# A change to a kernel

A Trainium2 kernel in Tile. Each change is traced through the code before it is run; then its result is given, and at the end why.

## The inputs

From the reference program:

~~~python
D_MODEL = 1024
BATCH = 1
SEQ = 512
DEPTH = 2
N_A = DEPTH // 2
N_B = DEPTH - N_A
HG_HEADS = 8
HG_EXPAND = 128
HG_FDIM = HG_HEADS * HG_EXPAND
HG_HEAD_V = D_MODEL // HG_HEADS
HG_CHUNK = 64
DA_HEADS = 8
DA_HEAD_DIM = D_MODEL // (2 * DA_HEADS)
DA_V_DIM = 2 * DA_HEAD_DIM
DA_QDIM = DA_HEADS * 2 * DA_HEAD_DIM
DA_VDIM_TOTAL = DA_HEADS * DA_V_DIM
Q_BLOCK = 128
REL_BUCKETS = 32
REL_MAX_DIST = 128
D_FF = 2816
CONV_W = 3
EPS = 1e-6
kernel_name = 'yoco_hgrn2_diffattn_convffn'
_drawn_inputs = setup_inputs
def setup_inputs(seed: int = 0) -> dict:
    key = jax.random.key(seed)
    ks = jax.random.split(key, 22)
    def nrm(k, shape, scale):
        return jax.random.normal(k, shape, jnp.float32) * scale
    def gain(k, shape):
        return 1.0 + nrm(k, shape, 0.02)
    D = D_MODEL
    return {
        'x': nrm(ks[0], (BATCH, SEQ, D), 1.0),
        'a_w_in': nrm(ks[1], (N_A, D, 3 * HG_FDIM + HG_HEADS * HG_HEAD_V), D ** -0.5),
        'a_w_out': nrm(ks[2], (N_A, HG_HEADS * HG_HEAD_V, D), (HG_HEADS * HG_HEAD_V) ** -0.5),
        'a_gnorm': gain(ks[3], (N_A, HG_HEADS * HG_HEAD_V)),
        'a_lb_logits': nrm(ks[4], (N_A + 1, HG_FDIM), 0.5),
        'b_w_q': nrm(ks[5], (N_B, D, DA_QDIM), D ** -0.5),
        'b_w_o': nrm(ks[6], (N_B, DA_VDIM_TOTAL, D), DA_VDIM_TOTAL ** -0.5),
        'b_lam_q1': nrm(ks[7], (N_B, DA_HEAD_DIM), 0.1),
        'b_lam_k1': nrm(ks[8], (N_B, DA_HEAD_DIM), 0.1),
        'b_lam_q2': nrm(ks[9], (N_B, DA_HEAD_DIM), 0.1),
        'b_lam_k2': nrm(ks[10], (N_B, DA_HEAD_DIM), 0.1),
        'b_subln': gain(ks[11], (N_B, DA_V_DIM)),
        'kv_norm': gain(ks[12], (D,)),
        'kv_w': nrm(ks[13], (D, DA_QDIM + DA_VDIM_TOTAL), D ** -0.5),
        'rel_table': nrm(ks[14], (REL_BUCKETS, DA_HEADS), 0.5),
        'norm_mix': gain(ks[15], (DEPTH, D)),
        'norm_ffn': gain(ks[16], (DEPTH, D)),
        'ffn_w_up': nrm(ks[17], (DEPTH, D, 2 * D_FF), D ** -0.5),
        'ffn_conv_w': nrm(ks[18], (DEPTH, CONV_W, 2 * D_FF), CONV_W ** -0.5),
        'ffn_conv_b': nrm(ks[19], (DEPTH, 2 * D_FF), 0.02),
        'ffn_w_down': nrm(ks[20], (DEPTH, D_FF, D), D_FF ** -0.5),
        'final_norm': gain(ks[21], (D,)),
    }
def setup_inputs(seed=0):
    import zlib
    import numpy as np
    out = dict(_drawn_inputs(seed))
    spreads = {}
    factors = {'a_gnorm': 4.178,
     'b_lam_k1': 24.272,
     'b_lam_q2': 21.912,
     'b_lam_k2': 33.955,
     'b_subln': 24.53,
     'kv_norm': 4.083,
     'norm_ffn': 2.907,
     'final_norm': 7.537,
     'b_lam_q1': 8.0,
     'ffn_conv_b': 2.777}
    for name, (base, spread) in spreads.items():
        noise = np.random.default_rng([zlib.crc32(name.encode()), seed]).standard_normal(out[name].shape)
        drawn = base * np.exp(spread * noise) if base else spread * noise
        out[name] = __import__('jax').numpy.asarray(drawn.astype(out[name].dtype))
    for name, factor in factors.items():
        out[name] = (out[name] * factor).astype(out[name].dtype)
    return out
~~~

## The kernel

This version passes the check below. Parts that the changes do not touch are left out, as marked.

~~~python
import math
from collections import deque
from contextlib import ExitStack
import numpy as np
import concourse.bass as bass
import concourse.tile as tile
from concourse import mybir
from concourse._compat import with_exitstack
F32 = mybir.dt.float32
F32R = mybir.dt.float32r
I32 = mybir.dt.int32
AF = mybir.ActivationFunctionType
ALU = mybir.AluOpType
AX = mybir.AxisListType
PSUM = bass.MemoryType.PSUM
P = 128
T = 512
D = 1024
KD = D // P
NH = 8
DFF = 2816
KF = DFF // P
EPS = 1e-6
KB, QB = 6, 3
ORDERED = {mybir.EngineType.PE, mybir.EngineType.DVE, mybir.EngineType.Activation, mybir.EngineType.Pool}
U0, U1, U2, U3 = 8, 2, 3, 1
class Trunk:
    def __init__(self, tc, a, o):
        self.tc, self.nc, self.a, self.o = tc, tc.nc, a, o
    def enter(self, ctx):
        tc = self.tc
        self.cp = ctx.enter_context(tc.tile_pool(name="const", bufs=1))
        self.wp = ctx.enter_context(tc.tile_pool(name="weights", bufs=3))
        self.xp = ctx.enter_context(tc.tile_pool(name="xsplit", bufs=2 * KD))
        self.sp = ctx.enter_context(tc.tile_pool(name="small", bufs=2))
        self.dp = ctx.enter_context(tc.tile_pool(name="scratch", bufs=1, space=bass.MemoryType.DRAM))
    def const(self, shape, name, src=None, dt=F32):
        t = self.cp.tile(shape, dt, tag=name, name=name)
        if src is not None:
            self.nc.sync.dma_start(t, src)
        return t
    def split(self, x, hi, lo, gain=None):
        nc = self.nc
        if gain is None:
            i = nc.scalar.copy(hi, x)
            j = nc.vector.tensor_tensor(lo, x, hi.bitcast(F32), ALU.subtract)
        else:
            i = nc.scalar.activation(hi, x, AF.Identity, scale=gain)
            j = nc.vector.scalar_tensor_tensor(lo, x, gain, hi.bitcast(F32), ALU.mult, ALU.subtract)
        self.last = (i.ins, j.ins)
    def x_split(self, n, g, pool=None):
        pool = pool or self.xp
        g = None if g is None else self.gain(g, n)
        hi = pool.tile([P, T], F32R, tag="xs", name=f"xh{n}", bufs=2 * KD)
        lo = pool.tile([P, T], F32R, tag="xs", name=f"xl{n}", bufs=2 * KD)
        self.split(self.x[n], hi, lo, g)
        return hi, lo
    def stage(self, src, width=1024, gain=None, k0=0, cols=P):
        st = self.wp.tile([P, 1024], F32, tag="wst", name="wst", bufs=3)
        self.nc.sync.dma_start(st[:, :width], src)
        if gain is not None:
            n = width // cols
            w = st[:, :width].rearrange("p (k c) -> p k c", k=n)
            g = self.gains[:, gain, k0:k0 + n].unsqueeze(2).broadcast_to([P, n, cols])
            self.nc.gpsimd.tensor_tensor(w, w, g, ALU.mult)
        return st
    def weight_tiles(self):
        return (self.wp.tile([P, 1024], F32R, tag="whi", name="whi"),
                self.wp.tile([P, 1024], F32R, tag="wlo", name="wlo"))
    def weight_split(self, st, width=1024):
        hi, lo = self.weight_tiles()
        self.split(st[:, :width], hi[:, :width], lo[:, :width])
        return hi, lo
    def weights(self, src, width=1024):
        return self.weight_split(self.stage(src, width), width)
    def mm3(self, out, s, m, start, stop):
        mm = self.nc.tensor.matmul
        mm(out, s[0], m[0], start=start, stop=False)
        mm(out, s[0], m[1], start=False, stop=False)
        mm(out, s[1], m[0], start=False, stop=stop)
    def banks(self, ctx, name, **tags):
        self.ps = ctx.enter_context(self.tc.tile_pool(name=f"ps_{name}", bufs=1, space=PSUM, reuse_waits="tile"))
        self.tags = tags
    def bank(self, tag="mm"):
        n, size = self.tags[tag]
        return self.ps.tile([P, size * T], F32, tag=tag, name=tag, bufs=n)
    def proj(self, ps, w, xs, ks, first=0, last=KD - 1):
        hi, lo = w[0], w[1]
        for k in ks:
            j = k - w[2] if len(w) > 2 else k
            c = slice(j * P, (j + 1) * P)
            self.mm3(ps, (hi[:, c], lo[:, c]), xs[k], k == first, k == last)
    def proj_first(self, items, xs, last, between=()):
        for n, (ps, w) in enumerate(items):
            self.proj(ps, w, xs, range(last))
            if n < len(between):
                between[n]()
        for ps, w in items:
            self.proj(ps, w, xs, [last])
    def norm_steps(self, acc, name, tag):
        got = []
        return (lambda: got.append(self.sums(acc, tag)),
                lambda: got.append(self.rstd(got[0], name, tag))), got
    def sq_add(self, acc, x, first):
        nc = self.nc
        if first:
            nc.scalar.activation(acc, x, AF.Square)
        else:
            sq = self.sp.tile([P, T], F32, tag="sq", name="sq", bufs=2)
            nc.scalar.activation(sq, x, AF.Square)
            nc.vector.tensor_tensor(acc, acc, sq, ALU.add)
    def rsqrt_steps(self, out, ms, n):
        v, sp = self.nc.vector, self.sp
        def tmp(dt=F32):
            return sp.tile([P, 4], dt, tag="rs", name="rs", bufs=18)[:, :n]
        i = tmp(I32)
        steps = [lambda: v.tensor_scalar(i, ms.bitcast(I32), -0.5, float(0x5F3759DF), ALU.mult, ALU.add)]
        def newton(r, rn):
            t, u = tmp(), tmp()
            return [lambda: v.scalar_tensor_tensor(t, r, -0.5, ms, ALU.mult, ALU.mult),
                    lambda: v.tensor_tensor(u, t, r, ALU.mult),
                    lambda: v.scalar_tensor_tensor(rn, u, 1.5, r, ALU.add, ALU.mult)]
# ... lines 123 to 128 left out
    def rsqrt(self, out, ms, n):
        for step in self.rsqrt_steps(out, ms, n):
            step()
    def sums(self, acc, tag, chunks=range(4)):
        ss = self.bank(tag)
        for c in chunks:
            self.nc.tensor.matmul(ss[:, c:c + 1], acc[:, c * P:(c + 1) * P], self.ones[:, 0:1], start=True, stop=True)
        return ss
    def rstd(self, ss, name, tag, n=D):
        nc, sp = self.nc, self.sp
        ms = sp.tile([P, 4], F32, tag="rms", name=f"rms_{name}")
        nc.vector.tensor_scalar(ms, ss[:, 0:4], 1.0 / n, EPS, ALU.mult, ALU.add)
        rc = sp.tile([P, 4], F32, tag="rcol", name=f"rcol_{name}")
        self.rsqrt(rc, ms, 4)
        dg = sp.tile([P, 4, P], F32, tag="rdiag", name=f"rdiag_{name}", bufs=1)
# ... lines 144 to 147 left out
        rb = sp.tile([P, T], F32, tag="rbc", name=f"rbc_{name}")
        nc.scalar.copy(rb, rb_ps)
        return rb, rc
    def setup(self):
        nc, a = self.nc, self.a
        nc.scalar.preload_act_table_set("sigmoid_and_others")
        self.gains = self.cp.tile([P, 7, KD], F32, tag="gains", name="gains")
        nc.scalar.dma_start(self.gains, a["gains"])
        self.x = [self.const([P, T], f"x{n}") for n in range(KD)]
        self.ones = self.const([P, P], "ones")
        nc.gpsimd.memset(self.ones, 1.0)
    def setup_rest(self):
        nc, a = self.nc, self.a
        pk = self.cp.tile([P, 497], F32, tag="pack", name="pack")
        nc.scalar.dma_start(pk, a["pack"])
        self.ident = pk[:, 0:128]
        self.lbl = pk[:, 128:144].rearrange("p (r h) -> p r h", r=2)
        self.cw = pk[:, 144:408].rearrange("p (l i n) -> p l i n", l=2, i=3)
        self.cb = pk[:, 408:496].rearrange("p (l n) -> p l n", l=2)
        self.subg = pk[:, 496:497]
        self.mask = self.cp.tile([P, 144], I32, tag="mask", name="mask")
        nc.scalar.dma_start(self.mask, a["c_mask"])
    def gain(self, which, n):
        return self.gains[:, which, n:n + 1]
    def hgrn(self, start, xs, acc, on_tile):
        tc, nc, a, sp = self.tc, self.nc, self.a, self.sp
        v, s = nc.vector, nc.scalar
        with ExitStack() as ctx:
            hp = ctx.enter_context(tc.tile_pool(name="hgrn", bufs=1))
# ... lines 177 to 187 left out
            dl = hp.tile([P, NH], F32, tag="dl", name="dl")
            v.tensor_tensor(dl, self.lbl[:, 0], self.lbl[:, 1], ALU.subtract)
            lb = hp.tile([P, NH], F32, tag="lb", name="lb")
            om = hp.tile([P, NH], F32, tag="om", name="om")
            s.activation(lb, dl, AF.Sigmoid)
            s.activation(om, dl, AF.Sigmoid, scale=-1.0)
            scd = [hp.tile([P, 4, P], F32, tag=f"scd{i}", name=f"scd{i}") for i in range(2)]
            sd = [hp.tile([P, 4, 32], F32, tag=f"sd{i}", name=f"sd{i}") for i in range(2)]
            for t in scd + sd:
                nc.gpsimd.memset(t, 0.0)
            oacc = hp.tile([P, T], F32, tag="oacc", name="oacc")
            ys = [(hp.tile([P, T], F32R, tag=f"yh{h}", name=f"yh{h}"),
                   hp.tile([P, T], F32R, tag=f"yl{h}", name=f"yl{h}")) for h in range(NH)]
            def big(tag, name, bufs):
                return hp.tile([P, T], F32, tag=tag, name=name, bufs=bufs)
            def project(n):
                w = self.weights(a["w_fqg"][n])
                ps = self.bank("mm")
                self.proj(ps, w, xs, range(KD))
                return ps
            def values(qt):
                ws = [self.weights(a["w_i"][qt, hf]) for hf in range(2)]
                vt = hp.tile([P, 4, 256], F32, tag="vt", name="vt", bufs=2)
# ... lines 211 to 220 left out
            def prep(h, f_ps, q_ps):
# ... lines 222 to 227 left out
                F = big("F", "F", 1)
# ... lines 229 to 235 left out
                r1 = hp.tile([P, 10, P], F32, tag="r1", name="r1", bufs=2)
# ... lines 237 to 244 left out
                suf = hp.tile([P, 2, P], F32, tag="suf", name="suf")
                tot = hp.tile([P, P], F32, tag="tot", name="tot")
# ... lines 247 to 250 left out
                kv_, k4v = by4(ks[1]), by4(k4)
                s.copy(k4v[:, 3], kv_[:, 3])
                v.tensor_tensor(k4v[:, 2], kv_[:, 2], F4[:, 3], ALU.mult)
                v.tensor_tensor(k4v[:, 0:2], kv_[:, 0:2], suf, ALU.mult)
                ks[4] = k4
                r2 = hp.tile([P, 7, 32, 4], F32, tag="r2", name="r2", bufs=1)
# ... lines 257 to 264 left out
                su2 = hp.tile([P, 2, 32], F32, tag="su2", name="su2")
                tot16 = hp.tile([P, 32], F32, tag="tot16", name="tot16")
# ... lines 267 to 270 left out
                k16 = big("K", "k16", KB)
                s.copy(by16(k16)[:, 3], by16(k4)[:, 3])
                v.tensor_tensor(by16(k16)[:, 2], by16(k4)[:, 2], bc4(t4[:, 3]), ALU.mult)
                v.tensor_tensor(by16(k16)[:, 0:2], by16(k4)[:, 0:2], bc4(su2), ALU.mult)
                ks[16] = k16
                qs = {16: big("Q", "q16", QB)}
                q16v = by16(qs[16])
                s.copy(q16v[:, 0], r2[:, 0])
                for i_, ty in ((1, 1), (2, 4), (3, 6)):
                    v.tensor_tensor(q16v[:, i_], r2[:, ty], bc4(t4[:, 0]), ALU.mult)
                b, tt = 16, tot16
                while b < 128:
# ... lines 283 to 286 left out
                    qn, kn = big("Q", f"q{2 * b}", QB), big("K", f"k{2 * b}", KB)
                    s.copy(half(qn)[:, 0], half(qs[b])[:, 0])
                    v.tensor_tensor(half(qn)[:, 1], half(qs[b])[:, 1], bcb(tv[:, 0]), ALU.mult)
                    s.copy(half(kn)[:, 1], half(ks[b])[:, 1])
                    v.tensor_tensor(half(kn)[:, 0], half(ks[b])[:, 0], bcb(tv[:, 1]), ALU.mult)
                    tn = hp.tile([P, n], F32, tag=f"tot{2 * b}", name=f"tot{2 * b}")
# ... lines 293 to 296 left out
            def intra(h, vt, r1, r2, qs, ks, tt):
                mm = nc.tensor.matmul
                pa = self.bank("at")
                for bk in range(16):
                    c, g = bk // 4, bk % 4
                    st = slice(32 * bk, 32 * bk + 32)
                    row = slice(32 * g, 32 * g + 32)
                    mm(pa[row, c * P:c * P + 80], ks[1][:, st], r1[:, :, 8 * bk:8 * bk + 8],
                       start=True, stop=True, tile_position=(0, 32 * g))
                    mm(pa[row, c * P + 80:c * P + 128], ks[4][:, st], r2[:, 1:7, 2 * bk:2 * bk + 2, :],
                       start=True, stop=True, tile_position=(0, 32 * g))
                pb = self.bank("at")
# ... lines 309 to 325 left out
                kt = hp.tile([P, 3 * P], F32, tag="kt", name="kt")
                s.copy(kt, pk[:, 0:3 * P])
                pv = self.bank("at")
                for c in range(3):
                    mm(ch(pv, c), ch(kt, c), vh(c), start=True, stop=True)
                S = hp.tile([P, 3, P], F32, tag="S", name="S")
                s.copy(S[:, 0], ch(pv, 0))
                for c in (1, 2):
                    v.scalar_tensor_tensor(S[:, c], S[:, c - 1], tt[:, c:c + 1], ch(pv, c), ALU.mult, ALU.add)
# ... lines 335 to 343 left out
                def put(dst, m, src):
                    m = m.unsqueeze(1).broadcast_to([P, 4] + list(m.shape)[1:])
                    v.copy_predicated(dst, m, src)
# ... lines 347 to 356 left out
                for g in range(4):
                    row = slice(32 * g, 32 * g + 32)
                    s.copy(sct[row, :, 32 * g:32 * g + 32], sdt[row])
                for g in range(2):
                    row = slice(64 * g, 64 * g + 32)
                    s.copy(sct[row, :, 64 * g + 32:64 * g + 64],
                           pb[row, 64:192].rearrange("p (c o) -> p c o", c=4))
                s.copy(sct[0:64, :, 64:128], pb[0:64, 192:448].rearrange("p (c o) -> p c o", c=4))
                po = self.bank("at")
                for j in range(4):
# ... lines 367 to 370 left out
            def gate(h, g_ps):
                ge, sg = big("tmp", "ge", 4), big("tmp", "sg", 4)
                v.tensor_tensor(ge, g_ps, rb, ALU.mult)
                s.activation(sg, ge, AF.Sigmoid)
                gg = big("gg", "gg", 2)
                v.tensor_tensor(gg, ge, sg, ALU.mult)
                return gg
            def keep(h, po):
                o = big("o", "o", 2)
                self.sq_add(oacc, po, h == 0)
                s.copy(o, po)
                return o
            def readout(h, o, gg):
                y = big("tmp", "y", 4)
                v.scalar_tensor_tensor(y, o, self.gain(6, h), gg, ALU.mult, ALU.mult)
                self.split(y, *ys[h])
# ... lines 387 to 402 left out
            readout(NH - 1, o[NH - 1], gg[1])
            steps, got = self.norm_steps(oacc, "o", "at")
            self.residual(a["w_ao"], ys, KD, on_tile, lambda: got[1][0], True, between=steps,
                          extra=[self.bank("at") for _ in range(2)])
    def residual(self, w_src, ys, kt, on_tile, rb=None, late=False, extra=(), between=(), final=None):
        v = self.nc.vector
        def finish(n, ps):
            if rb is not None:
                t = self.sp.tile([P, T], F32, tag="res", name="res", bufs=1)
                v.tensor_tensor(t, ps, rb(), ALU.mult)
                v.tensor_tensor(self.x[n], self.x[n], t, ALU.add)
            else:
                v.tensor_tensor(self.x[n], self.x[n], ps, ALU.add)
            on_tile(n)
        n0 = 0
        if late:
            n0 = 3
            banks = (list(extra) + [self.bank() for _ in range(n0)])[:n0]
            items = [(banks[n], self.weights(w_src[n])) for n in range(n0)]
            self.proj_first(items, ys, kt - 1, between)
            for n in range(n0):
                finish(n, items[n][0])
        for n in range(n0, KD):
            if final is not None and n == KD - 1:
                self.last_tile(w_src[n], ys, kt, *final)
                break
# ... lines 429 to 434 left out
    def last_tile(self, w_src, ys, kt, acc, out):
        nc, v, sp = self.nc, self.nc.vector, self.sp
        ws = []
        for k0 in range(0, kt, 8):
            wd = min(8, kt - k0)
            ws.append(self.weights(w_src[:, k0 * P:(k0 + wd) * P], wd * P))
        x = self.x[KD - 1]
        def product(ps, half, ks):
            t = slice(half * 256, half * 256 + 256)
            for k in ks:
                hi, lo = ws[k // 8]
                c = slice(k % 8 * P, k % 8 * P + P)
                self.mm3(ps[:, :256], (hi[:, c], lo[:, c]), (ys[k][0][:, t], ys[k][1][:, t]), k == 0, k == kt - 1)
        def squares(ps, half):
            t = slice(half * 256, half * 256 + 256)
            v.tensor_tensor(x[:, t], x[:, t], ps[:, :256], ALU.add)
            sq = sp.tile([P, T], F32, tag="sq", name="sq", bufs=2)
            nc.scalar.activation(sq[:, t], x[:, t], AF.Square)
            v.tensor_tensor(acc[:, t], acc[:, t], sq[:, t], ALU.add)
        def factor(half):
            ss = self.sums(acc, "mm", (2 * half, 2 * half + 1))
            ms = sp.tile([P, 4], F32, tag="rms", name="rms_fin")
            v.tensor_scalar(ms[:, :2], ss[:, 2 * half:2 * half + 2], 1.0 / D, EPS, ALU.mult, ALU.add)
            rc = sp.tile([P, 4], F32, tag="rcol", name="rcol_fin")
            self.rsqrt(rc[:, :2], ms[:, :2], 2)
            dg = sp.tile([P, 4, P], F32, tag="rdiag", name="rdiag_fin", bufs=1)
            for c in range(2):
                v.tensor_scalar(dg[:, c], self.ident, rc[:, c:c + 1], None, ALU.mult)
            return dg
        def finish(half, dg):
            t = slice(half * 256, half * 256 + 256)
            rb_ps = self.bank()
            nc.tensor.matmul(rb_ps[:, :256], self.ones, dg[:, 0:2].rearrange("p c t -> p (c t)"), start=True, stop=True)
            rb = sp.tile([P, T], F32, tag="rbc", name="rbc_fin")
            nc.scalar.copy(rb[:, :256], rb_ps[:, :256])
            for n0 in range(0, KD, 2):
                y = self.xp.tile([P, 2, 256], F32, tag="xs", name="fin", bufs=2 * KD)
                for n in (n0, n0 + 1):
                    if n in (3, 6):
                        g = self.xp.tile([P, T], F32, tag="xs", name="fing", bufs=2 * KD)
                        nc.scalar.activation(g[:, :256], self.x[n][:, t], AF.Identity, scale=self.gain(5, n))
                        nc.gpsimd.tensor_tensor(y[:, n - n0], g[:, :256], rb[:, :256], ALU.mult)
                    else:
                        v.scalar_tensor_tensor(y[:, n - n0], self.x[n][:, t], self.gain(5, n), rb_ps[:, :256],
                                               ALU.mult, ALU.mult)
                (nc.sync if n0 % 4 else nc.scalar).dma_start(
                    out[n0:n0 + 2, :, t].rearrange("n p t -> p n t"), y)
        first, second = self.bank(), self.bank()
        product(first, 0, range(kt))
        squares(first, 0)
        product(second, 1, range(8))
        dg = factor(0)
# ... lines 487 to 490 left out
    def ffn(self, layer, xs, acc, on_tile, final=None):
        tc, nc, a = self.tc, self.nc, self.a
        v, s = nc.vector, nc.scalar
        with ExitStack() as ctx:
            fp = ctx.enter_context(tc.tile_pool(name=f"ffn{layer}", bufs=1, reuse_waits="tile"))
            self.banks(ctx, f"ffn{layer}", mm=(8, 1))
            us = [fp.tile([P, T + 2], F32, tag=f"u{i}", name=f"u{i}") for i in range(3)]
            for u in us:
                nc.gpsimd.memset(u[:, 0:2], 0.0)
            hid = [(fp.tile([P, T], F32R, tag=f"hh{j}", name=f"hh{j}"),
                    fp.tile([P, T], F32R, tag=f"hl{j}", name=f"hl{j}")) for j in range(KF)]
            count = 0
            def conv(ps, n):
                nonlocal count
                u = us[count % 3]
                count += 1
                w = lambda i: self.cw[:, layer, i, n:n + 1]
                v.tensor_tensor(u[:, 2:], ps, rb, ALU.mult)
                c = fp.tile([P, T], F32, tag="c", name="c", bufs=3)
                s.activation(c, u[:, 2:], AF.Identity, bias=self.cb[:, layer, n:n + 1], scale=w(2))
                v.scalar_tensor_tensor(c, u[:, 1:T + 1], w(1), c, ALU.mult, ALU.add)
                v.scalar_tensor_tensor(c, u[:, 0:T], w(0), c, ALU.mult, ALU.add)
                return c
            def pair(j, pg, pv):
                cg = conv(pg, j)
                s.activation(cg, cg, AF.Silu)
                cv = conv(pv, KF + j)
                v.tensor_tensor(cv, cv, cg, ALU.mult)
                self.split(cv, *hid[j])
            up = a["w_up"][layer]
            first = [(self.bank("mm"), self.weights(up[n])) for n in range(3)]
            steps, got = self.norm_steps(acc, f"f{layer}", "mm")
            self.proj_first(first, xs, KD - 1, steps)
            rb = got[1][0]
            ps3 = self.bank("mm")
            self.proj(ps3, self.weights(up[3]), xs, range(KD))
            pair(0, first[0][0], first[1][0])
            pair(1, first[2][0], ps3)
            for j in range(2, KF):
                pp = []
                for n in (2 * j, 2 * j + 1):
                    ps = self.bank("mm")
                    self.proj(ps, self.weights(up[n]), xs, range(KD))
                    pp.append(ps)
                pair(j, *pp)
            self.residual(a["w_down"][layer], hid, KF, on_tile, final=final)
    def bias_vector(self):
        nc, a = self.nc, self.a
        tab = self.sp.tile([P, T], F32, tag="sq", name="btab", bufs=2)
        nc.scalar.dma_start(tab[0:32, 0:NH + 384], a["rel"])
        u = self.sp.tile([P, T], F32, tag="sq", name="bvec", bufs=2)
        nc.scalar.dma_start(u[0:NH, 0:384], a["c_neg"])
        ps = self.bank("at")
        nc.tensor.matmul(ps[:NH, :384], tab[0:32, 0:NH], tab[0:32, NH:NH + 384], start=True, stop=True)
        nc.vector.tensor_tensor(u[0:NH, 0:384], u[0:NH, 0:384], ps[:NH, :384], ALU.add)
        self.bdram = self.dp.tile([NH, 384], F32, tag="bdram", name="bdram")
        nc.sync.dma_start(self.bdram, u[0:NH, 0:384])
    def attention(self, xkv, acc, on_tile):
# ... lines 549 to 551 left out
        with ExitStack() as ctx:
            ap = ctx.enter_context(tc.tile_pool(name="attn", bufs=2, reuse_waits="tile"))
            self.banks(ctx, "attn", mm=(2, 1), sc=(4, 1), tp=(1, 1), po=(1, 1))
            anti = ap.tile([P, P], F32, tag="anti", name="anti", bufs=1)
            nc.sync.dma_start(anti, a["c_anti"])
            def minus_lambda():
                lm = ap.tile([64, 4], F32, tag="lm", name="lm", bufs=1)
                nc.sync.dma_start(lm, a["lam"])
                pr = ap.tile([64, 2], F32, tag="lmp", name="lmp", bufs=1)
                v.tensor_tensor(pr, lm[:, 0:4:2], lm[:, 1:4:2], ALU.mult)
                pl = self.bank("tp")
                mm(pl[:, 0:2], self.ones[0:64, :], pr, start=True, stop=True)
                e = ap.tile([P, 2], F32, tag="lme", name="lme", bufs=1)
                s.activation(e, pl[:, 0:2], AF.Exp)
                d = ap.tile([P, 1], F32, tag="lmd", name="lmd", bufs=1)
                v.tensor_tensor(d, e[:, 1:2], e[:, 0:1], ALU.subtract)
                lam = ap.tile([P, 1], F32, tag="lam", name="lam", bufs=1)
                v.tensor_scalar(lam, d, -LAMBDA_INIT, None, ALU.add)
                return lam
            nbs = {}
            def bias(h0):
                nb = nbs[h0 // 2] = ap.tile([P, 2, T], F32, tag="nb", name="nb")
                nc.gpsimd.memset(nb[:, :, 0:256], 0.0)
                hk = ap.tile([P, 2, 256], F32, tag="hk", name="hk", bufs=1)
                for i in range(2):
                    row = self.bdram[h0 + i, 0:256]
                    nc.sync.dma_start(hk[:, i], bass.AP(row.tensor, row.offset, [[1, P], [1, 256]]))
                def spread():
                    pb = self.bank("tp")
                    mm(pb, anti, hk.rearrange("p i x -> p (i x)"), start=True, stop=True)
                    s.copy(nb[:, :, 256:T], pb.rearrange("p (i x) -> p i x", i=2))
                return spread
            class Load:
                def __init__(me, src, gain=None, width=1024, k0=0, cols=P):
                    me.src, me.gain, me.width, me.k0, me.cols = src, gain, width, k0, cols
                def stage(me):
                    me.st = self.stage(me.src, me.width, me.gain, me.k0, me.cols)
                def divide(me):
                    me.w = self.weight_split(me.st, me.width)
            half = KD // 2
            def out_load(n, k0):
                return Load(a["w_o"][n, :, k0 * P:(k0 + half) * P], width=half * P)
            K = [[Load(a["w_kq"][2 * h], 2)] for h in range(NH)]
            Q = [[Load(a["w_kq"][2 * h + 1], 3)] for h in range(NH)]
            V = [[Load(a["w_v"][p, hf], 2, 1024, 4 * hf, 256) for hf in range(2)] for p in range(NH // 2)]
            O = [[out_load(n, k0) for n in range(KD)] for k0 in (0, half)]
            order = [*K[0], *Q[0], *K[1], *V[0], *Q[1]]
            for p in range(1, NH // 2):
                order += [*K[2 * p], *Q[2 * p], *K[2 * p + 1], *Q[2 * p + 1], *V[p]]
            order += O[0] + O[1]
            staged, ready, live, todo = deque(), deque(), [], deque(order)
            def stage_next(most=3):
                while todo and len(staged) < most:
                    staged.append(todo.popleft())
                    staged[-1].stage()
            def split_next():
                if staged and len(live) + len(ready) < 3:
                    ready.append(staged.popleft())
                    ready[-1].divide()
            def take(load):
                assert ready and ready[0] is load
                live.append(ready.popleft())
                return load.w
            for n in range(3):
                stage_next(1)
                split_next()
            stage_next(2)
            first = [(self.bank("sc"), take(w[0])) for w in (K[0], Q[0])]
            steps, got = self.norm_steps(acc, "n1", "sc")
            self.proj_first(first, xkv, KD - 1, steps)
            live.clear()
            rb, rc = got[1]
            rbq = ap.tile([P, T], F32, tag="rbq", name="rbq", bufs=1)
            v.tensor_scalar(rbq, rb, -0.125, None, ALU.mult)
            ys = [(ap.tile([P, T], F32R, tag=f"yh{h}", name=f"yh{h}", bufs=1),
                   ap.tile([P, T], F32R, tag=f"yl{h}", name=f"yl{h}", bufs=1)) for h in range(NH)]
            lam = minus_lambda()
            bias(0)()
            side, chain = deque(), deque()
            def some(most=1):
                for queue, most in ((side, most), (chain, 3)):
                    for _ in range(min(most, len(queue))):
                        queue.popleft()()
            lower, upper = slice(0, 64), slice(64, 128)
            parts = ((lower, upper), (upper, lower))
            qs, ks, vs = {}, {}, {}
            def evac(ps, by):
                t = ap.tile([P, T], F32, tag="kq", name="kq")
                v.tensor_tensor(t, ps, by, ALU.mult)
                return t
            def queries(h, ps):
                q = evac(ps, rbq)
                t = qs[h] = ap.tile([P, 2, T], F32R, tag="qs", name="qs")
                for c, (own, other) in enumerate(parts):
                    side.append(lambda c=c, own=own: s.copy(t[own, c], q[own]))
                for c, (own, other) in enumerate(parts):
                    side.append(lambda c=c, own=own, other=other:
                                v.tensor_tensor(t[other, c], q[own], t[own, c].bitcast(F32), ALU.subtract))
            def keys(h, ps):
                k = evac(ps, rb)
                hi = ap.tile([P, 2, T], F32R, tag="kh", name="kh")
                lo = ap.tile([P, T], F32R, tag="kl", name="kl")
                ks[h] = hi, lo
                def high(c, own, other):
                    s.copy(hi[own, c], k[own])
                    if h:
                        nc.gpsimd.tensor_copy(hi[other, c], k[own])
                    else:
                        s.copy(hi[other, c], k[own])
                for c, (own, other) in enumerate(parts):
                    side.append(lambda c=c, own=own, other=other: high(c, own, other))
                for c, (own, other) in enumerate(parts):
                    side.append(lambda c=c, own=own:
                                v.tensor_tensor(lo[own], k[own], hi[own, c].bitcast(F32), ALU.subtract))
            def product(load, done):
                ps, (hi, lo) = self.bank(), take(load)
                for k in range(KD):
                    c = slice(k * P, (k + 1) * P)
                    self.mm3(ps, (hi[:, c], lo[:, c]), xkv[k], k == 0, k == KD - 1)
                    if k == KD - 1:
                        live.remove(load)
                        done(ps)
                    yield k
            def values(p, js):
                if js[0] == 0:
                    for load in V[p]:
                        take(load)
                    vs[p] = ap.tile([P, 4, 256], F32, tag="vt", name="vt")
                for j in js:
                    ps = self.bank()
                    tk = slice(j * P, (j + 1) * P)
                    for k in range(KD):
                        hi, lo = V[p][k // 4].w
                        c = slice((k % 4) * 256, (k % 4) * 256 + 256)
                        self.mm3(ps[:, :256], (xkv[k][0][:, tk], xkv[k][1][:, tk]), (hi[:, c], lo[:, c]),
                                 k == 0, k == KD - 1)
                        if k == KD - 1:
                            s.activation(vs[p][:, j], ps[:, :256], AF.Identity, scale=rc[:, j:j + 1])
                            if j == 3:
                                for load in V[p]:
                                    live.remove(load)
                        if k % 2:
                            yield 4 * (j % 2) + k // 2
            def add(n, ps):
                v.tensor_tensor(self.x[n], self.x[n], ps, ALU.add)
            def out_product(n):
                load = O[0][n]
                ps, w = self.bank(), take(load)
                for k in range(half):
                    self.proj(ps, w, ys, [k], 0, half - 1)
                    if k == half - 1:
                        live.remove(load)
                        add(n, ps)
                    yield k
            late = []
            def late_product(n):
                load = O[1][n]
                late.append((n, self.bank("sc" if n < 2 else "mm"), take(load) + (half,), load))
                for k in range(half, KD - 1):
                    self.proj(late[-1][1], late[-1][2], ys, [k], half, KD - 1)
                    yield k - half
            def pair(p):
                yield from product(K[2 * p][0], lambda ps: keys(2 * p, ps))
                yield from product(Q[2 * p][0], lambda ps: queries(2 * p, ps))
                yield from product(K[2 * p + 1][0], lambda ps: keys(2 * p + 1, ps))
                yield from product(Q[2 * p + 1][0], lambda ps: queries(2 * p + 1, ps))
                yield from values(p, range(4))
            def products():
                yield from product(K[1][0], lambda ps: keys(1, ps))
                yield from values(0, (0, 1))
                yield from product(Q[1][0], lambda ps: queries(1, ps))
                yield from values(0, (2, 3))
                for p in range(1, NH // 2):
                    yield from pair(p)
                for n in range(KD):
                    yield from out_product(n)
                for n in range(3):
                    yield from late_product(n)
            work = products()
            def units(n, most=1):
                for _ in range(n):
                    k = next(work, None)
                    if k is None:
                        return
                    if k in (1, 2):
                        stage_next()
                    some(most)
            blocks, heads = {}, {}
            def scores(b):
                h, i = divmod(b, 4)
                if i == 0:
                    heads[h] = [ap.tile([P, 2, 4], F32, tag="sums", name="sums"),
                                ap.tile([P, 4], F32, tag="r0", name="r0"),
                                ap.tile([P, 4], F32, tag="oms", name="oms")]
                n = (i + 1) * P
                oi = slice(i * P, n)
                sc = [self.bank("sc")[:, :n] for c in range(2)]
                st = ap.tile([P, 2], F32, tag="stat", name="stat", bufs=4)
                pt = ap.tile([P, 2, T], F32, tag="p", name="p")
                for c in range(2):
                    row = slice(64 * c, 64 * c + 64)
                    mm(sc[c], qs[h][:, c, oi], ks[h][0][:, c, 0:n], start=True, stop=False)
                    mm(sc[c], qs[h][row, c, oi], ks[h][1][row, 0:n], start=False, stop=True)
                for c in range(2):
                    v.tensor_tensor_reduce(sc[c], sc[c], nbs[h // 2][:, h % 2, T - n:], 1.0, 3e38, ALU.add, ALU.min,
                                           st[:, c:c + 1])
                    s.activation(pt[:, c, :n], sc[c], AF.Exp, bias=st[:, c:c + 1], scale=-1.0,
                                 accum_out=heads[h][0][:, c, i:i + 1])
                blocks[b] = pt
            def weigh(b):
                h, i = divmod(b, 4)
                n = (i + 1) * P
                sums, r0 = heads[h][:2]
                pt = blocks.pop(b)
                r1 = ap.tile([P, 2], F32, tag="r1", name="r1", bufs=4)
                v.reciprocal(r1[:, 0:1], sums[:, 1, i:i + 1])
                v.reciprocal(r0[:, i:i + 1], sums[:, 0, i:i + 1])
                v.scalar_tensor_tensor(r1[:, 1:2], sums[:, 0, i:i + 1], r1[:, 0:1], lam, ALU.mult, ALU.mult)
                at = blocks[b] = ap.tile([P, T], F32, tag="at", name="at")
                v.scalar_tensor_tensor(at[:, :n], pt[:, 1, :n], r1[:, 1:2], pt[:, 0, :n], ALU.mult, ALU.add)
            def turn(b):
                n = (b % 4 + 1) * P
                at = blocks.pop(b)
                tp = self.bank("tp")
                for j in range(b % 4 + 1):
                    nc.tensor.transpose(tp[:, j * P:(j + 1) * P], at[:, j * P:(j + 1) * P], self.ident)
                aT = blocks[b] = ap.tile([P, T], F32, tag="aT", name="aT")
                s.copy(aT[:, :n], tp[:, :n])
            def gather(b):
                h, i = divmod(b, 4)
                aT = blocks.pop(b)
                sums, r0, ms = heads[h][:3]
                if i == 0:
                    heads[h].append(self.bank("po"))
                po = heads[h][3]
                oi = slice(i * P, (i + 1) * P)
                for j in range(i + 1):
                    mm(po[:, oi], aT[:, j * P:(j + 1) * P], vs[h // 2][:, j, (h % 2) * P:(h % 2 + 1) * P],
                       start=(j == 0), stop=(j == i))
                sq = self.sp.tile([P, T], F32, tag="sq", name="sq", bufs=2)
                s.activation(sq[:, :P], po[:, oi], AF.Square, scale=r0[:, i:i + 1], accum_out=ms[:, i:i + 1])
            def close(h):
                sums, r0, ms, po = heads.pop(h)
                o = ap.tile([P, T], F32, tag="o", name="o")
                me = ap.tile([P, 4], F32, tag="ome", name="ome")
                r = ap.tile([P, 4], F32, tag="or", name="or")
                by_token = o.rearrange("p (i x) -> p i x", i=4)
                def turn_back():
                    tp = self.bank("tp")
                    for i in range(4):
                        oi = slice(i * P, (i + 1) * P)
                        nc.tensor.transpose(tp[:, oi], o[:, oi], self.ident)
                    hi, lo = ys[h]
                    s.activation(hi, tp, AF.Identity, scale=self.subg2)
                    v.scalar_tensor_tensor(lo, tp, self.subg2, hi.bitcast(F32), ALU.mult, ALU.subtract)
                s.copy(o, po)
                chain.append(lambda: v.tensor_scalar(me, ms, 1.0 / P, EPS, ALU.mult, ALU.add))
                chain.extend(self.rsqrt_steps(r, me, 4))
                chain.append(lambda: v.tensor_tensor(r, r, r0, ALU.mult))
                chain.append(lambda: v.tensor_tensor(by_token, by_token, r.unsqueeze(2).broadcast_to([P, 4, P]),
                                                     ALU.mult))
                return turn_back
            with tc.manual_schedule(engines=ORDERED):
                keys(0, first[0][0])
                queries(0, first[1][0])
                some(8)
                units(2)
                split_next()
                units(2)
                split_next()
                units(U0 - 4)
                for b in range(-2, 4 * NH):
                    h, i = divmod(b + 2, 4)
                    if h < NH:
                        if i == 0 and h % 2 == 1 and h < NH - 1:
                            spread = bias(h + 1)
                        if i == 2 and h % 2 == 1 and h < NH - 1:
                            spread()
                        scores(b + 2)
                    units(U1, 0)
                    if 0 <= b + 1 < 4 * NH:
                        weigh(b + 1)
                    if b < 0:
                        split_next()
                        units(U2 + U3)
                        continue
                    turn(b)
                    split_next()
                    units(U2)
                    gather(b)
                    if b % 4 == 1 and b > 1:
                        back()
                    if len(ready) < 2:
                        split_next()
                    if b % 4 == 3:
                        back = close(b // 4)
                    units(U3)
                for _ in range(2):
                    split_next()
                    units(3)
                units(1000)
                while side or chain:
                    some()
                back()
                for n, ps, w, load in late:
                    self.proj(ps, w, ys, [KD - 1], half)
                    live.remove(load)
                    add(n, ps)
                    split_next()
                    on_tile(n)
                    stage_next()
                for n in range(len(late), KD):
                    ps, w = self.bank(), take(O[1][n])
                    self.proj(ps, w + (half,), ys, range(half, KD), half)
                    live.remove(O[1][n])
                    add(n, ps)
                    split_next()
                    on_tile(n)
                    stage_next()
LAMBDA_INIT = 0.8 - 0.6 * math.exp(-0.3 * 1)
def build(tc, a, o, stop=None):
    nc = tc.nc
    with ExitStack() as ctx:
# ... lines 875 to 877 left out
        def stage(g):
            acc = t.sp.tile([P, T], F32, tag="acc", name="acc")
            xs = []
            def on_tile(n):
                if g is not None:
                    xs.append(t.x_split(n, None if g == "plain" else g))
                t.sq_add(acc, t.x[n], n == 0)
            return xs, acc, on_tile
        xs, acc, _ = stage(0)
        st = [t.wp.tile([P, 1024], F32, tag="wst", name="wst", bufs=3) for _ in range(2)]
        for what, n in (("x", 0), (0, 0), ("x", 1), (1, 0), ("x", 2), ("x", 3), (0, 1), (1, 1),
                        ("x", 4), ("x", 5), ("x", 6), ("x", 7)):
            if what == "x":
                nc.sync.dma_start(t.x[n], a["x_t"][n])
            else:
                c = slice(n * T, (n + 1) * T)
                nc.sync.dma_start(st[what][:, c], a["w_fqg"][what][:, c])
        raw = [t.weight_tiles() for _ in range(2)]
        for n in range(KD):
            xs.append(t.x_split(n, 0))
            if n in (0, 3):
                c = slice(0, T) if n == 0 else slice(T, 2 * T)
                for w, (hi, lo) in zip(st, raw):
                    t.split(w[:, c], hi[:, c], lo[:, c])
        def dump():
            for n in range(KD):
                nc.sync.dma_start(o["out_t"][n], t.x[n])
        nxt = stage(1)
        t.hgrn(raw, xs, acc, nxt[2])
        t.subg2 = t.const([P, 1], "subg2")
        nc.vector.tensor_scalar(t.subg2, t.subg, 1.0 - LAMBDA_INIT, None, ALU.mult)
        if stop == "x1":
            return dump()
        xs, acc, nxt = nxt[0], nxt[1], stage("plain")
        t.ffn(0, xs, acc, nxt[2])
        if stop == "x2":
            return dump()
        xs, acc, nxt = nxt[0], nxt[1], stage(4)
        t.attention(xs, acc, nxt[2])
        if stop == "x3":
            return dump()
        xs, acc, nxt = nxt[0], nxt[1], stage(None)
        t.ffn(1, xs, acc, nxt[2], (nxt[1], o["out_t"]))
def columns(vec):
    return np.ascontiguousarray(vec.reshape(-1, P).T)
def by_tile(w):
    k, n = w.shape
    return np.ascontiguousarray(w.reshape(k // P, P, n // P, P).transpose(2, 1, 0, 3).reshape(n // P, P, k))
def by_quarter(w):
    return np.ascontiguousarray(w.reshape(2, 4, P, 4, 256).transpose(3, 0, 2, 1, 4).reshape(4, 2, P, 1024))
def score_mask():
# ... lines 929 to 931 left out
    for y, (i, g) in enumerate(kinds):
        for n in range(8):
            if i == "q":
                m[:, y * 8 + n] = s == 4 * n + g
            else:
                m[:, y * 8 + n] = s == 4 * n + i - 1 - g
    kinds = [(1, 0), (2, 0), (3, 0), (2, 1), (3, 1), (3, 2)]
    for y, (i, g) in enumerate(kinds):
        for n in range(2):
            m[:, 80 + y * 8 + n * 4:80 + y * 8 + n * 4 + 4] = (s // 4 == 4 * n + i - 1 - g)[:, None]
    m[:, 128:144] = (s < 16)[:, None]
    return m
def t5_buckets():
# ... lines 945 to 988 left out
def kernel(**inputs):
# ... lines 990 to 993 left out
    a = {k[3:-5]: nc.dram_tensor(k, v.shape, mybir.dt.from_np(v.dtype), kind="ExternalInput").ap()
         for k, v in arrays.items()}
    out = nc.dram_tensor("out_0_dram", (KD, P, T), F32, kind="ExternalOutput").ap()
    with tile.TileContext(nc) as tc:
        build(tc, a, {"out_t": out})
    r = run_bass_kernel_spmd(nc, [arrays], core_ids=[0])
    got = np.asarray(r.results[0]["out_0_dram"]).reshape(D, T)
    return np.ascontiguousarray(got.T).reshape(1, T, D)
~~~

## The check

Each version is built for the chip and then run in the instruction-level simulator with its race detector on. The run must end, and the outputs must be finite and agree with the reference within bounds. A version can fail by a data race, a semaphore race, a deadlock, NaN or inf, wrong values, a read of memory that it has not written, or a refusal by the build. The simulator fills memory that was never written with NaN and refuses most reads of bytes that still belong to an earlier tile. Tile gives a tile its slot at its first write; tiles of one tag take their slots in the order in which the code first writes them, while other ready work may be reordered; a deadlock over slots is found when the kernel is built.

## Change 1, to the kernel above

~~~diff
--- before.py
+++ after.py
@@ -586,8 +586,12 @@
                     me.src, me.gain, me.width, me.k0, me.cols = src, gain, width, k0, cols
                 def stage(me):
                     me.st = self.stage(me.src, me.width, me.gain, me.k0, me.cols)
-                def divide(me):
-                    me.w = self.weight_split(me.st, me.width)
+                def high(me):
+                    me.w = self.weight_tiles()
+                    s.copy(me.w[0][:, :me.width], me.st[:, :me.width])
+                def low(me):
+                    c = slice(0, me.width)
+                    v.tensor_tensor(me.w[1][:, c], me.st[:, c], me.w[0][:, c].bitcast(F32), ALU.subtract)
             half = KD // 2
             def out_load(n, k0):
                 return Load(a["w_o"][n, :, k0 * P:(k0 + half) * P], width=half * P)
@@ -599,16 +603,24 @@
             for p in range(1, NH // 2):
                 order += [*K[2 * p], *Q[2 * p], *K[2 * p + 1], *Q[2 * p + 1], *V[p]]
             order += O[0] + O[1]
-            staged, ready, live, todo = deque(), deque(), [], deque(order)
+            staged, ready, lows, live, todo = deque(), deque(), deque(), [], deque(order)
             def stage_next(most=3):
                 while todo and len(staged) < most:
                     staged.append(todo.popleft())
                     staged[-1].stage()
-            def split_next():
+            def high_next():
                 if staged and len(live) + len(ready) < 3:
                     ready.append(staged.popleft())
-                    ready[-1].divide()
+                    ready[-1].high()
+                    lows.append(ready[-1].low)
+            def low_next():
+                while lows:
+                    lows.popleft()()
+            def split_next():
+                high_next()
+                low_next()
             def take(load):
+                low_next()
                 assert ready and ready[0] is load
                 live.append(ready.popleft())
                 return load.w
@@ -616,13 +628,6 @@
                 stage_next(1)
                 split_next()
             stage_next(2)
-            first = [(self.bank("sc"), take(w[0])) for w in (K[0], Q[0])]
-            steps, got = self.norm_steps(acc, "n1", "sc")
-            self.proj_first(first, xkv, KD - 1, steps)
-            live.clear()
-            rb, rc = got[1]
-            rbq = ap.tile([P, T], F32, tag="rbq", name="rbq", bufs=1)
-            v.tensor_scalar(rbq, rb, -0.125, None, ALU.mult)
             ys = [(ap.tile([P, T], F32R, tag=f"yh{h}", name=f"yh{h}", bufs=1),
                    ap.tile([P, T], F32R, tag=f"yl{h}", name=f"yl{h}", bufs=1)) for h in range(NH)]
             lam = minus_lambda()
@@ -635,12 +640,12 @@
             lower, upper = slice(0, 64), slice(64, 128)
             parts = ((lower, upper), (upper, lower))
             qs, ks, vs = {}, {}, {}
-            def evac(ps, by):
+            def evac(ps, scale=1.0):
                 t = ap.tile([P, T], F32, tag="kq", name="kq")
-                v.tensor_tensor(t, ps, by, ALU.mult)
+                v.scalar_tensor_tensor(t, ps, scale, rb, ALU.mult, ALU.mult)
                 return t
             def queries(h, ps):
-                q = evac(ps, rbq)
+                q = evac(ps, -0.125)
                 t = qs[h] = ap.tile([P, 2, T], F32R, tag="qs", name="qs")
                 for c, (own, other) in enumerate(parts):
                     side.append(lambda c=c, own=own: s.copy(t[own, c], q[own]))
@@ -648,16 +653,13 @@
                     side.append(lambda c=c, own=own, other=other:
                                 v.tensor_tensor(t[other, c], q[own], t[own, c].bitcast(F32), ALU.subtract))
             def keys(h, ps):
-                k = evac(ps, rb)
+                k = evac(ps)
                 hi = ap.tile([P, 2, T], F32R, tag="kh", name="kh")
                 lo = ap.tile([P, T], F32R, tag="kl", name="kl")
                 ks[h] = hi, lo
                 def high(c, own, other):
                     s.copy(hi[own, c], k[own])
-                    if h:
-                        nc.gpsimd.tensor_copy(hi[other, c], k[own])
-                    else:
-                        s.copy(hi[other, c], k[own])
+                    nc.gpsimd.tensor_copy(hi[other, c], k[own])
                 for c, (own, other) in enumerate(parts):
                     side.append(lambda c=c, own=own, other=other: high(c, own, other))
                 for c, (own, other) in enumerate(parts):
@@ -812,6 +814,11 @@
                                                      ALU.mult))
                 return turn_back
             with tc.manual_schedule(engines=ORDERED):
+                first = [(self.bank("sc"), take(w[0])) for w in (K[0], Q[0])]
+                steps, got = self.norm_steps(acc, "n1", "sc")
+                self.proj_first(first, xkv, KD - 1, steps)
+                live.clear()
+                rb, rc = got[1]
                 keys(0, first[0][0])
                 queries(0, first[1][0])
                 some(8)
@@ -836,13 +843,14 @@
                         units(U2 + U3)
                         continue
                     turn(b)
-                    split_next()
+                    high_next()
                     units(U2)
                     gather(b)
+                    low_next()
                     if b % 4 == 1 and b > 1:
                         back()
                     if len(ready) < 2:
-                        split_next()
+                        high_next()
                     if b % 4 == 3:
                         back = close(b // 4)
                     units(U3)
~~~

### Trace

1. The hunks in order.
 - `Load.divide` becomes `high` (both weight tiles named, ScalarE copy into `whi`) and `low` (VectorE subtract into `wlo`, reading `wst` and `whi`).
 - A deque `lows` appears; `split_next` is `high_next` plus `low_next`; `take` starts with `low_next()`.
 - The first K/Q projections, the norm steps and `live.clear()` leave the unordered part; `rbq` goes.
 - `evac` takes a float and uses `scalar_tensor_tensor` on PSUM `ps` and SBUF `rb`, into `kq`.
 - For head 0 the `hi[other, c]` copy moves from ScalarE to GpSimd.
 - The removed projection block reappears at the head of `manual_schedule`.
 - In the loop, `split_next` after `turn` becomes `high_next`; `low_next` follows `gather`; the conditional split becomes `high_next`.

2. Is `wlo` always written before a matmul reads it? Weights reach matmuls through `take`, or in `values` through `.w` after `take(load)` on both V loads. `take` empties `lows` first, so every load in `ready` has its subtract emitted. For O loads `width` is 512: `high` writes `:512`, `low` writes `0:512`, and `proj` with `ks` of four tiles reads columns 0 to 511. The tuple from `weight_tiles()` also supports `take(load) + (half,)`. Closed by `low_next()` in `take`.

3. Does `assert ready and ready[0] is load` still hold? `ready` changes at the same points as before: each `high_next` stands where a `split_next` stood, with the same test `len(live) + len(ready) < 3`. At the start three splits put K0, Q0, K1 in `ready`; both takes and `live.clear()` still precede `units(2)`, which takes K1. Nothing between the old and new positions calls `take` or a split. The order is unchanged.

4. Are `rb` and `rc` bound before use? `evac` and `values` are closures; `rb, rc = got[1]` runs before `keys(0, ...)`. `minus_lambda` and `bias(0)()` use neither, only bank `tp`, whose single slot passes from `pl` to `pb` after the Exp reads `pl`. Names close.

5. Can the moved block stall when ordered? TensorE order: K0 for k=0..6, `sums`, Q0 for k=0..6, the `rb_ps` matmul, then k=7 of both. `sums` needs `acc`, finished during the FFN. The `rb_ps` matmul needs the VectorE rsqrt chain, which needs only `ss`. Banks `sc`: two products, `ss`, `rb_ps`, four in four slots. The middle of `rstd` is left out; the verdict does not guess at it. No printed edge points forward.

6. Is `evac` legal and right? One PSUM input, one SBUF input, an immediate: the Trainium skill (VectorE row and text of the PSUM page) allows at most one tensor input from PSUM, and there is one. (ps · -0.125) · rb differs from ps · (-0.125 · rb) by nothing in normal range, since 0.125 is a power of two. For keys the factor is 1.0.

7. GpSimd copy for head 0: both operands are SBUF. It writes `hi[64:128, 0]` and `hi[0:64, 1]`; ScalarE writes the opposite halves. The `lo` subtract reads only `hi[own, c]`, from ScalarE. No Pool instruction reads the copies; TensorE does, across an engine dependency Tile tracks. `kq` slot reuse by K1's evac now waits on these Pool copies. Before them on Pool stand only the V0 gain multiplies, whose `wst` slots come free from splits already emitted. No cycle.

8. Does a postponed `low` form a cycle over `wst`, three slots? With A high but not low, staged tiles can be three, so four claims exist; the newest staged DMA waits for A's subtract, emitted later. Let S be that stage, with its Pool multiply, and L the subtract. A deadlock needs something on VectorE before L that depends on something queued behind S.

9. Could ScalarE `high` read a blocked tile? At most two lows are pending: the conditional one and the next iteration's after `turn`. With A pending and staged [B, C, D], only D is blocked. Popping B leaves A and B pending; E may then be staged, and D and E are blocked while C has its slot. The next `high_next` follows `low_next`. Tiles get slots in first-write order, so the oldest staged one is never blocked. Closed.

10. Could Pool work behind S hold VectorE before L? Candidates are `memset(nb)` and `hi[other]` copies, reaching VectorE through `scores`. Here U0..U3 are 8, 2, 3, 1, so each iteration runs 6 units; iteration t starts with 8+6t done. K1 ends at unit 8, head 1 is scored at t=4 (32 units). K2 ends at 40, Q2 at 48, head 2 is scored at t=8 (56). K3 ends at 56, head 3 is scored at t=12 (80). K4 ends at 88, head 4 is scored at t=16 (104). Key copies are issued 16 or more units before their scores, while L comes within the same or the next iteration. Head 0's copies, in `some(8)`, precede any postponed low: that phase uses `split_next`.

11. The memset: `bias(h + 1)` at i=0 with h odd, `spread()` at i=2. L is emitted by the end of the i=0 iteration, so the ScalarE copy into `nb` two iterations later finds Pool released. The `hk` DMA on SP is also needed only at i=2.

12. Could `evac` before L need a Pool copy behind S through `kq` (two slots)? The slot belongs to an evac two back, at least 16 units earlier. The S-to-L window is at most an iteration or so, and `side` runs at least four of any six units' entries. The copy is therefore out before the window. Closed.

13. `whi` and `wlo`: a `high_next` is allowed only with fewer than three live or ready, after the old load's last matmul is emitted, so both slots release from earlier instructions. `wlo` first writes follow the same load order through the deque. Tail: the loop's final conditional `high_next` is flushed by the `split_next` after the loop or by a `take`; no low is lost.

14. SBUF: `rbq` frees 2 KiB per partition, nothing is added. `self.last` is no longer set by these loads; its users are not among the printed lines, and `x_split` still sets it.

15. Weighing: no fault found. The riskiest access is the stage DMA into a `wst` slot still held by a postponed `low`; it is closed by `low_next()` after `gather(b)` and in `take`, both ahead of any VectorE wait on Pool work behind it. The residual risk is the unseen middle of `rstd` under the fixed order. The forecast is a pass.

Verdict before the run: it passes the check (chance of passing: 88 in 100).

### Result

The version passed the check.

## Why change 1 passed

A near version read memory that it had not written, or went out of bounds:

~~~text
RuntimeError: Attempt to read data for sbuf tensor wlo_8119 (id: 1276) accessed memory that's potentially conflicting with
  - wlo_7714 (line 69, 
~~~

From that version to this one:

~~~diff
--- before.py
+++ after.py
@@ -621,4 +621,5 @@
                 low_next()
             def take(load):
+                low_next()
                 assert ready and ready[0] is load
                 live.append(ready.popleft())
~~~

A load's `wlo` half is now written later than its `whi` half. The loop calls `high_next()` after `turn(b)`, then `units(U2)`, and reaches `low_next()` only after `gather(b)`. Inside `units(U2)` a product can `take` that same load. `take` therefore begins with `low_next()`, so every pending subtract is emitted before a matmul reads `w[1]`.

By hand count, not run, the first place that needs this is at the output products. The counted units before them are 176, and iteration 28 starts there. Its first unit takes `O[0][0]`, and `high_next()` makes `O[0][1]` ready with its subtract pending. `units(U2)` runs units 179 to 181. Unit 180 ends the first four-unit product and 181 takes `O[0][1]`, before `gather(b)` and `low_next()`.

The near version lacks only that line in `take`. Its message, a read of `wlo_8119` conflicting with `wlo_7714`, is a matmul reading a `wlo` tile that nothing has written yet, in bytes of an earlier `wlo` tile. The reading instruction is not named, so the `O[0][1]` product is only the likely one. The deciding rule comes from the check's statement and the message: a tile gets its slot at its first write, and most reads of an earlier tile's bytes are refused.

On a chip. No chip run of this version is shown, and a pass in the simulator leaves that open.

The trace in hindsight. The forecast was right. Step 2 decided it, with `low_next()` in `take`.
Step 7 is false in "only the V0 gain multiplies": the K0, Q0 and K1 multiplies and the `nb` memset of `bias(0)` also precede on Pool.
Step 10 is false in "issued 16 or more units before their scores": K2 ends at unit 40, its copies go out after units 41 and 42, and head 2 is scored at 56, so 15 and 14 units.
Step 12 is false in "at least 16 units earlier": K1 reuses K0's `kq` slot 8 units later.
The pass settles the doubts over slot deadlock and the fixed order. Steps 5 and 14 touched left-out lines.

To carry over. When the writing of one half of a tile pair is put in a queue to be emitted later, check that every path that hands the pair to a reader empties the queue first, counting the units between the two calls up to the shortest products.
